# A change to a kernel

A Trainium2 kernel in Tile. Each change is traced through the code before it is run; then its result is given, and at the end why.

## The inputs

From the reference program:

~~~python
D_MODEL = 1024
BATCH = 1
SEQ = 2048
DEPTH = 1
HEAD_DIM = 64
N_ATTN_HEADS = 12
ATTN_WIDTH = N_ATTN_HEADS * HEAD_DIM
N_FOURIER_GROUPS = 4
FOURIER_GROUP_DIM = 64
FOURIER_WIDTH = N_FOURIER_GROUPS * FOURIER_GROUP_DIM
MIX_WIDTH = ATTN_WIDTH + FOURIER_WIDTH
IN_PROJ_WIDTH = 3 * ATTN_WIDTH + FOURIER_WIDTH
DILATED_PATTERNS = ((128, 1), (512, 4), (2048, 16))
N_REL_BUCKETS = 32
REL_MAX_DISTANCE = 1024
D_FF = 2816
CONV_WIDTH = 3
EPS = 1e-6
NEG_INF = -1e30
kernel_name = "hymba_dilated_fnet_convglu_block"
_first_inputs = setup_inputs
_narrow_inputs = setup_inputs
~~~

The reference program's inputs, by name, type and shape:

~~~text
x: float32 [1, 2048, 1024]
norm_mix_gain: float32 [1, 1024]
w_in: float32 [1, 1024, 2560]
attn_out_gain: float32 [1, 768]
rel_bias_table: float32 [32, 12]
fourier_w: float32 [1, 4, 64, 64]
fourier_b: float32 [1, 4, 64]
fourier_out_gain: float32 [1, 256]
w_out: float32 [1, 1024, 1024]
norm_ffn_gain: float32 [1, 1024]
w_gate: float32 [1, 1024, 2816]
w_val: float32 [1, 1024, 2816]
conv_w: float32 [1, 3, 2816]
conv_b: float32 [1, 2816]
w_down: float32 [1, 2816, 1024]
final_norm_gain: float32 [1024]
~~~

## The kernel

This version passes the check below. Parts that the changes do not touch are left out, as marked.

~~~python
import math
from contextlib import ExitStack
import numpy as np
import concourse.bass as bass
import concourse.tile as tile
import concourse.bass_isa as bass_isa
from concourse import mybir
F32 = mybir.dt.float32
F16 = mybir.dt.float16
BF16 = mybir.dt.bfloat16
I32 = mybir.dt.int32
AF = mybir.ActivationFunctionType
OP = mybir.AluOpType
AX = mybir.AxisListType.X
PSUM = bass.MemoryType.PSUM
DRAM = bass.MemoryType.DRAM
S = 2048
D = 1024
NH = 12
HD = 64
NP = NH // 2
KT = D // 128
# ... lines 23 to 26 left out
NK = NF // 2
# ... lines 28 to 30 left out
VW = 2 * (HD + 1)
RW = HD + 2
RESIDUES = (0, 8, 15, 1, 9, 7, 14, 2, 10, 6, 13, 3, 11, 5, 12, 4)
BRANCHES = ((128, 1), (512, 4), (2048, 16))
R_MIX, R_ATT, R_FOU, R_FFN, R_CW, R_CB = 0, 8, 14, 16, 24, 24 + 3 * NF
N_ROWS = R_CB + NF
def _shape_constants():
# ... lines 38 to 42 left out
    for b, (_, d) in enumerate(BRANCHES):
# ... lines 44 to 60 left out
    hi = tw.astype(np.float16)
    lo = (tw - hi.astype(np.float64)).astype(np.float16)
    dft = np.stack([hi, lo], 0).transpose(3, 2, 1, 0, 4).copy()
# ... lines 64 to 66 left out
    for k, m in enumerate((np.cos(a), np.sin(a))):
# ... lines 68 to 76 left out
def sub(ap, off, dims):
    return bass.AP(tensor=ap.tensor, offset=ap.offset + off, ap=dims)
class Staged:
# ... lines 80 to 106 left out
    def split(self, w, c0=0):
        nc, k0 = self.b.nc, 0
        for x, eng in zip(w, (nc.vector, nc.gpsimd) if len(w) > 1 else (nc.gpsimd,)):
            src = self.st[:, k0:k0 + x.shape[2], c0:c0 + x.shape[3]]
            nc.scalar.activation(x[:, 0], src, AF.Copy)
            eng.tensor_tensor(x[:, 1], src, x[:, 0], op=OP.subtract)
            k0 += x.shape[2]
        return w, self.inv
def halves(w):
    return [w[:, :, :4], w[:, :, 4:]]
class Block:
    def __init__(self, tc, io, dbg=None, pairs=NP, stop=None):
        self.tc, self.nc, self.io = tc, tc.nc, io
        self.dbg = dbg or {}
        self.pairs = pairs
# ... lines 122 to 143 left out
    def split(self, hi, lo, src, scale):
        nc = self.nc
        nc.scalar.activation(hi, src, AF.Copy, scale=scale)
        nc.vector.scalar_tensor_tensor(lo, src, scale, hi, op0=OP.mult, op1=OP.subtract)
    def split_w(self, hi, lo, src, scale):
        nc = self.nc
        nc.vector.tensor_scalar(src, src, scale, None, op0=OP.mult)
        nc.scalar.activation(hi, src, AF.Copy)
        nc.gpsimd.tensor_tensor(lo, src, hi, op=OP.subtract)
    def rstd(self, ss, dim, name, unit2=None, width=None):
        nc, sm = self.nc, self.small
        n = ss.shape[-1]
        new = lambda x: sm.tile([128, width or n], F32, name=name + x)[:, :n]
        v = new("_v")
# ... lines 158 to 162 left out
        y = new("_y")
        nc.scalar.activation(y, v, AF.Sqrt)
        r = new("_r")
        nc.vector.reciprocal(r, y)
        t = new("_t")
# ... lines 168 to 172 left out
    def rsqrt(self, r, v, name):
# ... lines 174 to 179 left out
        for _ in range(3):
# ... lines 181 to 183 left out
    def mm3(self, out, lh, ll, rh, rl, first, last):
# ... lines 185 to 187 left out
        t.matmul(out, ll, rh, start=False, stop=last)
    def dma(self, dst, src, **kw):
        return self.nc.sync.dma_start(dst, src, **kw)
    def in_order(self, i0, i1=None):
        last = {}
        for i in self.nc.cur_bb.bb.instructions[i0:i1]:
            if i.engine in last:
                self.tc.add_manual_dep(i, last[i.engine].name, mybir.DependencyInfo(
                    mybir.DependencyClass.NoSync, mybir.DependencyReason.DATA), reason="order")
            last[i.engine] = i
    def run(self):
        tc, nc, io = self.tc, self.nc, self.io
        with ExitStack() as ctx:
# ... lines 201 to 203 left out
            self.attn_d = self.dram.tile([S, AW], F32, name="attn_d")
            self.x2_d = self.dram.tile([S, D], F32, name="x2_d")
            self.wst = ec(self.pool("wst", 2))
            with ExitStack() as mid:
# ... lines 208 to 210 left out
                if self.stop == "attn":
                    nc.sync.dma_start(self.out_ap, self.attn_d[:, :self.pairs * 128])
# ... lines 213 to 215 left out
                self.A0 = self.gc.tile([128, 7, 2, 4, 128], F16, name="A0")
                self.small = ec(self.pool("smB", 3))
                self.h2T = ec(self.pool("h2", 1)).tile([128, 2, KT, S], F16, name="h2T")
# ... lines 219 to 225 left out
    def pool(self, name, bufs, space=None, **kw):
# ... lines 227 to 229 left out
    def gains(self, first):
# ... lines 231 to 251 left out
        for j, (a, b) in enumerate(cuts):
# ... lines 253 to 269 left out
    def to_T(self, rows_of, dst, kt0, kts, gcol, mk, n_t0, n_t):
        nc = self.nc
        for k in range(kts):
            t = mk()
            for j in range(n_t):
                nc.tensor.transpose(t[:, j * 128:(j + 1) * 128], rows_of[j][:, k * 128:(k + 1) * 128], self.eye)
            sl = slice(n_t0 * 128, (n_t0 + n_t) * 128)
            self.split(dst[:, 0, kt0 + k, sl], dst[:, 1, kt0 + k, sl], t[:, :n_t * 128],
                       self.gs[:, gcol + k:gcol + k + 1])
# ... lines 279 to 285 stand in the diff
            hT = tc.alloc_tile_pool(name="hT", bufs=1, side="right", reuse_waits="tile")
            self.hT = hT.tile([128, 2, KT, S], F16, name="hT")
            self.qkp = ec(self.pool("qkp", 1))
            fu = self.fu = tc.alloc_tile_pool(name="fu", bufs=1, reuse_waits="tile")
            pv = tc.alloc_tile_pool(name="pv", bufs=1, side="right", reuse_waits="tile")
            with self.pool("psS", 1, PSUM) as self.ps:
                self.mm_bufs = 8
                self.bias, self.vb = {}, {}
                w1 = self.project(pv)
                for u in self.fourier(self.uT, pv, w1):
                    if u == "rows":
# ... lines 297 to 300 left out
                        self.v_blocks(0, self.order(0)[0])
# ... lines 302 to 306 left out
            self.ps = ec(self.pool("psA", 1, PSUM))
            self.mm_bufs = 2
            self.attention(hT)
    def mmtile(self):
        return self.ps.tile([128, 512], F32, name="mm", bufs=self.mm_bufs)
    def bias_load(self, xr):
        self.hot, tab = [], xr.tile([32, NH], F32, name="tab")
        self.dma(tab, self.io["rel_bias_table"])
        for j in range(3):
# ... lines 316 to 318 left out
            self.hot.append(t)
# ... lines 320 to 327 left out
    def spread_bias(self, p):
        if p < self.pairs:
            self.dma(self.bias_d[p], sub(self.bias_1, p * 6 * 384, [[0, 128], [1, 6 * 384]]))
    def project(self, pv):
        nc, io, sm = self.nc, self.io, self.small
        xr = self.tc.alloc_tile_pool(name="xr", bufs=1, side="right", reuse_waits="tile")
        uT = self.uT = [self.fu.tile([128, 2, S], F16, name=f"uT{j}") for j in range(2)]
        rows, stat, W = {}, {}, {}
        def load(c, js=range(4), queue=nc.sync):
            for j in js:
                rows.setdefault(c, []).append(xr.tile([128, D], F32, name="x", bufs=4))
# ... lines 339 to 345 left out
        def norm(c, js):
            r = self.rstd(stat[c][:, js[0]:js[-1] + 1], D, "xr", width=4)
            for i, j in enumerate(js):
# ... lines 349 to 354 left out
        def fourier_in(c, j):
            o, sl, js = self.mmtile(), slice(c * 512, (c + 1) * 512), slice(j * 128, (j + 1) * 128)
            w = W["f"]
            for k in range(KT):
                self.mm3(o, w[:, 0, k, js], w[:, 1, k, js], self.hT[:, 0, k, sl], self.hT[:, 1, k, sl],
                         k == 0, k == KT - 1)
            return lambda: self.split(uT[j][:, 0, sl], uT[j][:, 1, sl], o, 2.0 ** -19)
# ... lines 362 to 373 left out
        w = pv.tile([128, 2, KT, 256], F16, name="w_v")
# ... lines 375 to 382 left out
                nc.gpsimd.tensor_tensor(wv.st[:, 6:], wv.st[:, 6:], wv.s[:, 0:1, None].to_broadcast([128, 8 - 6, 256]),
                                        op=OP.mult)
            if k == 3:
                nc.scalar.activation(w[:, 0, :6], wv.st[:, :6], AF.Copy, scale=wv.s[:, 0:1])
            if k == 3:
                nc.vector.scalar_tensor_tensor(w[:, 1, :6], wv.st[:, :6], wv.s[:, 0:1], w[:, 0, :6], op0=OP.mult,
                                               op1=OP.subtract)
        nc.scalar.activation(w[:, 0, 6:], wv.st[:, 6:], AF.Copy)
# ... lines 391 to 397 stand in the diff
        def first_f():
            self.finv = self.const.tile([128, 1], F32, name="finv")
            nc.vector.tensor_copy(self.finv, wf.inv)
            wf.split(halves(W["f"]))
        def bound_f():
            W["f"] = xr.tile([128, 2, KT, 256], F16, name="wf")
            wf.bound(W["f"][:, 0]).root()
        def next_load():
            W["1"] = self.staged("w_in", 2 * AW + 256, "w1")
        def next_split():
            W["1"] = W["1"].split(halves(pv.tile([128, 2, KT, 256], F16, name="w_v")))
# ... lines 409 to 437 left out
        qk = None
        out = None
        for c in range(4):
            for a in range(4):
# ... lines 442 to 446 left out
                for fn in hooks.get((c, "V", a), []):
                    fn()
            for j in range(2):
# ... lines 450 to 452 left out
                for fn in hooks.get((c, "U", j), []):
                    fn()
            qk = qk or self.qk_units(0)
            for q in range(16):
                next(qk)()
# ... lines 458 to 460 left out
                for fn in hooks.get((c, "Q", q), []):
# ... lines 462 to 464 left out
    def value_half(self, pv, wv, j, t2, a):
# ... lines 466 to 471 left out
        def products():
            if a == 0:
                self.v_r = pv.tile([128, 2, 4, VW], F16, name="vrow", bufs=2)
                nc.gpsimd.memset(self.v_r[:, :, :, HD:HD + 1], 1.0)
                nc.gpsimd.memset(self.v_r[:, :, :, VW - 1:VW], 0.0)
            keep.append((self.mmtile()[:, :256], self.v_r))
            tok = slice((2 * t2 + a) * 128, (2 * t2 + a + 1) * 128)
# ... lines 479 to 481 left out
        def evacuate():
            o, v = keep[0]
            self.split(v[:, a, :, 0:HD], v[:, a, :, HD + 1:VW - 1], o.rearrange("p (h d) -> p h d", d=HD), 2.0 ** -19)
# ... lines 485 to 507 left out
    def new_wqk(self, i):
        return self.qkp.tile([128, 2, KT, 128], F16, name=f"wqk{i}")
    def qk_scale(self, p):
# ... lines 511 to 514 left out
        al = self.small.tile([128, 4], F32, name="alpha")
        t = al[:, 0:1]
# ... lines 517 to 519 left out
        nc.vector.tensor_scalar(al[:, 1:2], t, -1.0, None, op0=OP.mult)
        nc.vector.tensor_scalar(al[:, 2:3].bitcast(I32), t.bitcast(I32), -1, 254 << 23, op0=OP.mult, op1=OP.add)
        self.al[p] = al
    def qk_split(self, i, new=True):
        w = self.wq[i] = self.new_wqk(i) if new else self.wq[i]
        self.nc.scalar.activation(w[:, 0], self.qk_w[:, i], AF.Copy)
        self.nc.gpsimd.tensor_tensor(w[:, 1], self.qk_w[:, i], w[:, 0], op=OP.subtract)
    def qk_weights(self, p):
        self.qk_load(p)
        for i in range(2):
            self.qk_max(i)
        self.qk_scale(p)
        for i in range(2):
# ... lines 533 to 539 stand in the diff
            if k == 0:
                keep["o"], keep["w"] = self.mmtile(), self.wq[i]
            o, w = keep["o"], keep["w"]
            self.mm3(o, w[:, 0, k], w[:, 1, k], hT[:, 0, k, sl], hT[:, 1, k, sl], k == 0, k == KT - 1)
# ... lines 544 to 568 stand in the diff
        else:
            self.timers.setdefault(self.G + n, []).append(fn)
    def load_bias(self, p, b):
        w, off = (256, 0) if b < 2 else (128, 64)
        t = self.at1.tile([128, 2, w], F32, name=f"bias{b}", bufs=1 + b // 2)
        for h in range(2):
            base, pitch = p * 128 * 6 * 384 + (3 * h + b) * 384 + 127 + off, 6 * 384 - 1
            self.dma(t[:, h], sub(self.bias_d, base, [[pitch, 128], [1, w]]))
        self.bias[p, b] = t
    def scale_bias(self, p, b):
        self.nc.vector.tensor_scalar(self.bias[p, b], self.bias[p, b], self.al[p][:, 2:3], None, op0=OP.mult)
    def v_blocks(self, p, b):
        d = BRANCHES[b][1]
        v = self.vb[p, b] = self.at1.tile([128, 16, 2, VW], F16, name="vb", bufs=2)
        n = S // d // 128
        row = NP * 2 * VW
        for r in range(d) if n > 1 else [0]:
            dims = [[d * row, 128], [128 * d * row, n] if n > 1 else [row, 16], [1, 2 * VW]]
            cnt = n if n > 1 else 16
# ... lines 588 to 594 stand in the diff
        last = n == self.pairs
        if not last:
            at(0, lambda: self.spread_bias(n))
            first = self.order(n)[0] == 1
            times = ((1, 18, 32), (2, 22, 33), (0, 41, 46)) if self.order(p)[0] else ((0, 18, 32), (2, 22, 33), (1, 33, 38) if first else (1, 34, 46))
            for b, load, scale in times:
                at(load, lambda b=b: self.load_bias(n, b))
                at(scale, lambda b=b: self.scale_bias(n, b))
        if n + 1 == self.pairs:
# ... lines 604 to 606 left out
        elif not last:
            at(6, lambda: self.qk_load(n + 1))
            at(21, lambda: self.qk_max(0))
            at(24, lambda: self.qk_max(1))
            at(29, lambda: self.qk_scale(n + 1))
            for i, g in enumerate((34, 41)):
                at(g, lambda i=i: self.qk_split(i))
        g = 0
        for i, b in enumerate(self.order(p)):
            nxt = (p, self.order(p)[i + 1]) if i < 2 else (n, self.order(n)[0])
# ... lines 617 to 622 stand in the diff
                at(mix, lambda q4=q4: self.mix(p - 1, q4, self.nc.gpsimd, 4))
        if last:
            for q4, load, mix, put in ((0, 28, 32, 3), (1, 29, 36, 3), (2, 36, 40, 2), (3, 40, 44, 2)):
                at(load, lambda q4=q4: self.others(p, q4))
                at(mix, lambda q4=q4, put=put: self.mix(p, q4, self.nc.vector if q4 == 3 else self.nc.gpsimd, put))
            at(20, self.m_gains)
            at(37, lambda: [self.m_load(n) for n in range(3)])
            for i, n in enumerate((41, 42, 43)):
# ... lines 631 to 633 left out
    def share(self, p, n):
        if p + 1 == self.pairs:
# ... lines 636 to 638 left out
        return 1 if n < 38 or p + 2 < self.pairs else 0
    def attention(self, hT):
        nc, tc = self.nc, self.tc
        self.timers, self.pipe, self.R0, self.Ro = {}, [], {}, {}
        self.G, self.late = 0, []
        fill = (u for p in range(1, self.pairs) for u in self.qk_units(p))
        for p in range(self.pairs):
            self.plan(p)
            if p + 1 == self.pairs:
                fill = self.fourier
            count = 0
# ... lines 650 to 659 stand in the diff
                            assert next(fill, None) is None
                            hT.release()
                            self.wp = tc.alloc_tile_pool(name="wp", bufs=1, side="right", reuse_waits="tile")
                            self.rows, self.mst, self.mT, self.wo = {}, {}, {}, []
        us = list(self.fourier)
        for i in range(5):
            for fn in self.timers.pop(self.G, []):
                fn()
            n = -(-len(us) // (5 - i))
            self.step(None, None, us[:n])
            us = us[n:]
            self.G += 1
        while self.timers:
            self.G = min(self.timers)
            for fn in self.timers.pop(self.G):
# ... lines 675 to 677 left out
        self.G = None
    def batches(self, p, b):
        at = self.at
        if b == 0:
            for q4 in range(4):
                R = at.tile([128, 4, 2, RW], F32, name="R0", bufs=7)
                groups = []
                for g in range(2):
                    m = 4 * q4 + 2 * g - 1
                    tiles = [(1, 0, m if m >= 0 else "edge"), (1, 0, m + 1)]
                    groups += [(tiles, h, 2 * g, g == 1 and h == 1) for h in range(2)]
                self.R0[p, q4] = R
                yield R, groups, None
        elif b == 1:
            for rho in range(4):
                R = at.tile([128, 4, 2, RW], F32, name="R", bufs=4)
                groups = []
                for g in range(2):
                    tiles = [(4, rho, 2 * g), (4, rho, 2 * g + 1 if g == 0 else "edge")]
                    groups += [(tiles, h, 2 * g, g == 1 and h == 1) for h in range(2)]
                yield R, groups, lambda R=R, rho=rho: self.rows_dma(R, self.acc_d[1], p * S * 2 * RW, 2 * RW, 4, rho,
                                                                    0, slice(0, 3), 3, out=True)
        else:
            for g in range(4):
                R = at.tile([128, 4, 2, RW], F32, name="R", bufs=4)
                tiles = [(16, 4 * g + j, None) for j in range(4)]
                yield R, [(tiles, h, 0, h == 1) for h in range(2)], lambda R=R, g=g: self.dma(
                    sub(self.acc_d[2], p * S * 2 * RW + 4 * g * 2 * RW, [[16 * 2 * RW, 128], [1, 4 * 2 * RW]]),
                    R.rearrange("p t h r -> p (t h r)"))
    def step(self, new, fin, units):
        self.pipe = [(new, fin)] + self.pipe[:4]
        back = lambda n: self.pipe[n][0] if n < len(self.pipe) else None
        if back(4):
            back(4)[5]()
            if self.pipe[4][1]:
                self.pipe[4][1]()
        if back(2):
            back(2)[2]()
        if new:
            new[0]()
        if back(2):
            back(2)[3]()
        for u in units[:1]:
            u()
        if new:
            new[1]()
        if back(3):
            back(3)[4]()
        for u in units[1:]:
            u()
    def others(self, p, q4):
        out = self.Ro[p, q4] = []
        for b in (1, 2):
            o = self.at.tile([128, 4, 2, RW], F32, name=f"Ro{b}", bufs=2)
            self.rows_dma(o, self.acc_d[b], p * S * 2 * RW, 2 * RW, 1, 0, *self.rows0(q4))
            out.append(o)
    def mix(self, p, q4, eng, put):
        Rs = [self.R0.pop((p, q4))] + self.Ro.pop((p, q4))
        e = self.weigh(Rs)
        if put:
            self.after(1, lambda: self.mixed(p, q4, Rs, e, eng, put))
        else:
            self.mixed(p, q4, Rs, e, eng, put)
    def mixed(self, p, q4, Rs, e, eng, put):
# ... lines 742 to 744 left out
        if p + 1 == self.pairs and q4 > 1:
            self.late.append(store)
        elif put:
            self.after(put, store)
        else:
            store()
    def rows0(self, q4):
        return (0, slice(1, 4), 0) if q4 == 0 else (4 * q4 - 1, slice(0, 4), None)
    def rows_dma(self, R, dst, base, row, d, r, m0, full, edge, out=False, w=None):
        w = w or row
        L = S // d
        parts = [(slice(0, 128), full, [[d * row, 128], [128 * d * row, full.stop - full.start], [1, w]],
                  (64 + 128 * m0) * d + r)]
        if edge is not None:
            e = slice(edge, edge + 1)
            parts += [(slice(0, 64), e, [[d * row, 64], [1, w]], r),
                      (slice(64, 128), e, [[d * row, 64], [1, w]], (L - 64) * d + r)]
        for pp, tt, dims, tok in parts:
            v = R[pp, tt]
            v = v.rearrange("p t h r -> p t (h r)") if len(dims) == 3 else v.rearrange("p t h r -> p (t h r)")
            m = sub(dst, base + tok * row, dims)
            if out:
# ... lines 767 to 804 stand in the diff
                nc.vector.tensor_tensor_reduce(s_sb[:, o:o + wd], s_ps[:, o:o + wd], bias[:, h, bc:bc + wd],
                                               alpha[:, 1:2], 3.0e38, OP.add, OP.min, nm)
            keep["p"] = s_sb
        def expo():
            s_sb = keep["p"]
            for j, (o, wd, _, _) in enumerate(plan):
                nm = R[:, t0 + j, h, RW - 1:RW]
                nc.scalar.activation(s_sb[:, o:o + wd], s_sb[:, o:o + wd], AF.Exp, scale=-1.0, bias=nm)
        def turn():
            pt = ps.tile([128, 512], F32, name="pt", bufs=2)
            for o in range(0, tot, 128):
                nc.tensor.transpose(pt[:, o:o + 128], keep["p"][:, o:o + 128], self.eye)
            pT = at.tile([128, 2, 512], F16, name="pT", bufs=2)
# ... lines 818 to 823 left out
        def sums():
            pT = keep["pT"]
            keep["av"] = []
            for j0 in range(0, len(plan), 2):
                av = ps.tile([128, 512], F32, name="av", bufs=2)
                keep["av"].append(av)
                for j in range(2):
                    o, wd, _, pieces = plan[j0 + j]
                    a = j * (HD + 1)
                    for (pp, _, _, blocks) in pieces:
                        for i, n in enumerate(blocks):
                            c = slice(o + i * 128 + pp.start, o + i * 128 + pp.stop)
                            d = av[pp, a:a + HD + 1]
                            self.mm3(d, pT[:, 0, c], pT[:, 1, c], vb[:, n, h, :HD + 1], vb[:, n, h, HD + 1:],
                                     i == 0, i == len(blocks) - 1)
        def rows():
            for i, av in enumerate(keep["av"]):
                dst = R[:, t0 + 2 * i:t0 + 2 * i + 2, h, :HD + 1]
                src = av[:, :2 * (HD + 1)].rearrange("p (j v) -> p j v", j=2)
                if i:
                    nc.vector.tensor_copy(dst, src)
                else:
                    nc.scalar.activation(dst, src, AF.Copy)
        return scores, expo, turn, rest, sums, rows
    def weigh(self, Rs):
        nc, sm = self.nc, self.small
        nm = [R.rearrange("p t h r -> p (t h) r")[:, :, RW - 1] for R in Rs]
# ... lines 851 to 858 left out
    def merge(self, p, Rs, e, eng):
        nc, at, sm = self.nc, self.at, self.small
        V = [R.rearrange("p t h r -> p (t h) r") for R in Rs]
# ... lines 862 to 871 left out
        for i in range(3):
            dst = m if i == 0 else V[i][:, :, :HD]
            eng.tensor_tensor(dst, V[i][:, :, :HD], e[:, i, :, None].to_broadcast([128, 8, HD]), op=OP.mult)
            if i:
                eng.tensor_tensor(m, m, dst, op=OP.add)
        return m
    def channel_load(self, xr):
# ... lines 879 to 883 left out
        for g in range(4):
            q = slice((g % 2) * 64, (g % 2) * 64 + 64)
            self.dma(self.wb[q, g // 2, q], sub(io["fourier_w"], g * 4096, [[64, 64], [1, 64]]))
    def channel_map(self, xr):
# ... lines 888 to 898 left out
        cw = self.fu.tile([128, 2, 2, 2, 128], F16, name="cw")
        self.split(cw[:, 0], cw[:, 1], cwf, s[:, 0:1])
        self.cw, self.cinv = cw, self.const.tile([128, 1], F32, name="cinv")
        nc.vector.tensor_copy(self.cinv, cinv)
    def fourier_tables(self, js):
# ... lines 904 to 906 left out
        for i in js:
            self.tw[i] = self.fu.tile([128, 2, 2, 128], F16, name="tw", bufs=3)
            self.dma(self.tw[i], self.io["c_dft"][:, RESIDUES[i]])
    def fourier(self, uT, pv, w1):
        nc, io, sm = self.nc, self.io, self.small
        fp = self.tc.alloc_tile_pool(name="fg", bufs=1, side="right", reuse_waits="tile")
# ... lines 913 to 918 left out
        nc.vector.tensor_scalar(self.kap[:, 1:2], self.kap[:, 1:2], math.sqrt(S * 64.0), None, op0=OP.mult)
        nc.vector.tensor_scalar(kp, kp, 1.0 / math.sqrt(S * 64.0), None, op0=OP.mult)
        nc.vector.tensor_tensor(self.kap[:, 2:3], kp, kp, op=OP.mult)
        G = fp.tile([128, 16, 256], F32, name="G")
        X = [G[:, r] for r in range(9)]
        Y = [None] + [G[:, 8 + r] for r in range(1, 8)]
# ... lines 925 to 927 left out
        R, zs, gs = RESIDUES, {}, {}
        def channels(i):
            o = zs[i] = self.mmtile()
            ov = o.rearrange("p (k j n) -> p k j n", k=2, j=2)
            tok = slice(R[i], S - 15 + R[i], 16)
            for j in range(2):
                self.mm3(ov[:, :, j], uT[j][:, 0, tok], uT[j][:, 1, tok], cw[:, 0, j], cw[:, 1, j], True, True)
        def parts(i):
            z = fp.tile([128, 2, 768], F16, name="z", bufs=2)
            self.split(z[:, 0, 256:], z[:, 1, 256:], zs[i], 2.0 ** -20)
# ... lines 938 to 945 left out
        def gather(i):
            g, r = gs.pop(i), R[i]
# ... lines 948 to 969 left out
        def w2_split():
            w = [pv.tile([128, 2, 4, 256], F16, name="w_2"),
                 pv.tile([128, 2, KT, 128], F16, name="wo_s").rearrange("p x (k i) n -> p x k (i n)", i=2)]
            w = w2[0].split(w)
# ... lines 974 to 977 left out
        for i in range(-1, 16):
# ... lines 979 to 985 left out
            if i < 1 or i % 2:
                mm, out = vs.pop(0)
                mm()
                todo.append(out)
# ... lines 990 to 1009 left out
        if self.pairs > 1:
            for n, fn in ((6, lambda: self.qk_load(1)), (12, lambda: self.qk_max(0)), (13, lambda: self.qk_max(1)),
                          (14, lambda: self.qk_scale(1)), (15, lambda: self.qk_split(0)), (16, lambda: self.qk_split(1))):
                steps.setdefault(n, []).append(fn)
        for n in range(len(vs)):
# ... lines 1015 to 1018 left out
            for fn in steps.get(n, []):
                fn()
            mm()
            todo.append(out)
            if n == 14:
                self.m_d = [self.dram.tile([128, 2, S], F16, name=f"m_d{k}") for k in range(2)]
                for k in range(2):
                    self.dma(self.m_d[k], self.mT[k])
# ... lines 1027 to 1032 left out
    def dft16(self, fp, X, Y):
# ... lines 1034 to 1038 left out
        c, k1, k3 = math.sqrt(0.5), math.cos(math.pi / 8), math.cos(3 * math.pi / 8)
        free = [fp.tile([128, 2, 768], F16, name="z", bufs=2).rearrange("p a n -> p (a n)").bitcast(F32) for _ in range(2)]
        free = [t[:, i * 256:(i + 1) * 256] for t in free for i in range(3)]
        new = lambda: free.pop(0)
        rows = self.rows16
        def both(u, v):
            o = new()
# ... lines 1046 to 1048 left out
        def ends(s1, C, Sn, s2=None):
            o = new()
# ... lines 1051 to 1053 left out
            free.append(C)
# ... lines 1055 to 1062 left out
        free.append(M3)
        ends(4, C4, S4)
        C2, S2 = new(), new()
# ... lines 1066 to 1075 left out
        g, a, b = new(), new(), new()
        stt(g, O2, c, O0, op0=M, op1=A)
        stt(O0, O2, -c, O0, op0=M, op1=A)
        ts(a, O1, k1, None, op0=M)
        stt(a, O3, k3, a, op0=M, op1=A)
        ts(b, O1, k3, None, op0=M)
        stt(b, O3, -k1, b, op0=M, op1=A)
# ... lines 1083 to 1087 left out
        g, a, b = new(), new(), new()
# ... lines 1089 to 1091 left out
        stt(a, P3, k1, a, op0=M, op1=A)
        ts(b, P1, k1, None, op0=M)
# ... lines 1094 to 1120 left out
    def fourier_turn(self, rows, e):
        nc = self.nc
        for h in range(2):
            for k in range(2):
# ... lines 1125 to 1127 left out
                m = self.mT[k].rearrange("p x (s n) -> p x s n", n=128)[:, :, 8 * h + e:8 * h + e + 7:2]
                self.split(m[:, 0], m[:, 1], t.rearrange("p (s n) -> p s n", n=128), self.gs[:, R_FOU + k:R_FOU + k + 1])
    def out_weights(self, pool, n):
        nc, sm = self.nc, self.small
        if n == 0:
            self.p_d = self.dram.tile([S, D], F32, name="p_d")
            self.wo_d = self.dram.tile([128, 2, KT, D], F16, name="wo_d")
# ... lines 1135 to 1151 left out
        for i in range(4):
            w, c = pool.tile([128, 2, KT, 128], F16, name="wo_s"), n * 512 + i * 128
            st[i // 2].split([w], i % 2 * 128)
# ... lines 1155 to 1157 left out
    def fourier_out(self):
        nc, io = self.nc, self.io
        w, mT, out = [], {}, {}
        order = [14, 15, 12, 13, *range(12)]
        def weights(k):
            w.append(self.new_wqk(k).rearrange("p x k n -> p x (k n)"))
            self.dma(w[k], self.wo_d[:, :, 6 + k])
        def load(i):
            self.dma(slots[i % 4], sub(io["x"], order[i] * 128 * D, [[D, 128], [1, D]]))
        def rows(q):
            mT[q] = self.wp.tile([128, 2, 2, 512], F16, name="fT", bufs=4)
            for k in range(2):
                self.dma(mT[q][:, k], self.m_d[k][:, :, q * 512:(q + 1) * 512])
        def part(i, t, n, k):
            if k == 0:
                out["o"] = self.mmtile()
            o, m = out["o"], mT[t // 4]
            ts_, ns = slice(t % 4 * 128, (t % 4 + 1) * 128), slice(n * 512, (n + 1) * 512)
# ... lines 1176 to 1180 left out
            if n == 1:
                self.after(1, lambda: self.dma(sub(self.p_d, t * 128 * D, [[D, 128], [1, D]]), slots[i % 4]))
                if i + 4 < 16:
                    self.after(3, lambda: load(i + 4))
        weights(0)
        slots = [self.wst.tile([128, KT, 256], F32, name="wst_v").rearrange("p (j k) n -> p j (k n)", j=2) for i in range(2)]
        slots = [x[:, j] for x in slots for j in range(2)]
# ... lines 1188 to 1195 left out
        for i, t in enumerate(order):
# ... lines 1197 to 1199 left out
    def wo_load(self, k):
        w = self.wp.tile([128, 2, 2, 512], F16, name="fT", bufs=4).rearrange("p x k n -> p x (k n)") if k == 5 else self.wp.tile([128, 2, D], F16, name=f"wo{k}")
        self.dma(w, self.wo_d[:, :, k])
        self.wo.append(w)
    def runs(self, i):
        return [(slice(0, 128), 128 * i - 64)] if i else [(slice(0, 64), 0), (slice(64, 128), S - 64)]
    def tok_dma(self, t, i, dst, w, out=False, queue=None):
        for pp, r0 in self.runs(i):
            d = sub(dst, r0 * w, [[w, pp.stop - pp.start], [1, w]])
# ... lines 1209 to 1226 left out
    def m_turn(self, n):
        self.mT[n] = self.wp.tile([128, 2, 6, 128], F16, name="mT", bufs=3)
# ... lines 1229 to 1247 left out
    def out_proj(self):
# ... lines 1249 to 1251 left out
        with ExitStack() as ctx:
            ec = ctx.enter_context
            op = ec(self.pool("op", 1))
            ps = ec(self.pool("psB", 1, PSUM))
            w, xs, os, hs, st = self.wo, {}, {}, {}, {}
# ... lines 1257 to 1273 left out
            def h_norm(n, r):
                hs[n] = h = op.tile([128, D], F32, name="h2", bufs=2)
# ... lines 1276 to 1324 left out
    def glu(self):
# ... lines 1326 to 1334 left out
        with ExitStack() as ctx:
# ... lines 1336 to 1338 left out
            ps = self.psC = ec(self.pool("psC", 1, PSUM))
# ... lines 1340 to 1345 left out
            def prod(n, a, b, first=True, last=True, again=False, halves=None):
                for cs in ((0,), (1,)) if halves else ((0, 1),):
                    n = halves[cs[0]] if halves else n
                    for k in range(4):
                        for (x, y) in ((0, 0), (0, 1), (1, 0)):
                            for c in cs:
                                sl = slice(c * 512, (c + 1) * 512)
# ... lines 1353 to 1356 left out
            add, sub_ = OP.add, OP.subtract
# ... lines 1358 to 1360 left out
            for j in range(NF):
# ... lines 1362 to 1457 left out
                for c in range(2):
                    sl = slice(c * 512, (c + 1) * 512)
# ... lines 1460 to 1465 left out
    def h_sums(self, ga, B, which, spare):
# ... lines 1467 to 1471 left out
        x, y, lo = {"T1T2": ("12", "11", (("T1", g), ("T2", v))), "T3": ("22", "12", (("T3", v),)),
# ... lines 1473 to 1536 left out
    def parts(self, dst, src):
        hi, lo = [dst[:, :, x].rearrange("p s k n -> p s (k n)") for x in range(2)]
        self.nc.scalar.activation(hi, src, AF.Copy)
        self.nc.gpsimd.tensor_tensor(lo, src, hi, op=OP.subtract)
# ... lines 1541 to 1546 left out
    def gate(self, j, t, gt, cw, a, b, now=True):
        nc = self.nc
        stt = nc.vector.scalar_tensor_tensor
        nc.scalar.activation(t[:, a:b], gt[:, a:b], AF.Identity, scale=cw[:, 1:2],
                             bias=self.vec[:, R_CB + j:R_CB + j + 1])
# ... lines 1552 to 1562 left out
    def glu_act(self, go, j, gt, val, inv):
        t = go.tile([128, S], F32, name="act", bufs=2)
        self.gate(j, t, gt, self.conv_w(j, inv), 0, S, False)
        def rest():
            self.nc.scalar.activation(t, t, AF.Silu)
            yield
            for x in (1, 0):
                hs = slice(x * S // 2, (x + 1) * S // 2)
# ... lines 1571 to 1589 left out
    def down_parts(self, k, f, o, b12):
        for d, src in ((o[:, 0], f[:, 0]), (b12, f[:, 1]), (o[:, 1:3], f[:, 2:])):
            if d is None:
                continue
            hi, lo = (d[:, 0], d[:, 1]) if len(d.shape) == 3 else (d[:, :, 0], d[:, :, 1])
# ... lines 1595 to 1601 left out
    def down_first(self):
# ... lines 1603 to 1616 left out
        _, ap = self.pow2(am[:, :NK], 0, "amx", NK)
# ... lines 1618 to 1624 left out
    def down(self):
        tc, nc, io, sm = self.tc, self.nc, self.io, self.small
        with ExitStack() as ctx:
            ec = ctx.enter_context
            dp = ec(self.pool("dp", 1))
            ps = ec(self.pool("psD", 1, PSUM))
            bank = lambda: ps.tile([128, 512], F32, name="d", bufs=8)
            half = self.half
            other = lambda: dp.tile([128, 512], F32, name="other", bufs=2)
# ... lines 1634 to 1795 left out
            def last(t, x, p):
                lo, hi = slice(0, 512), slice(512, 1024)
# ... lines 1798 to 1800 left out
                add = lambda d, v: nc.gpsimd.tensor_tensor(d, d, v, op=OP.add)
# ... lines 1802 to 1870 left out
~~~

## The check

Each version is built for the chip and then run in the instruction-level simulator with its race detector on. The run must end, and the outputs must be finite and agree with the reference within bounds. A version can fail by a data race, a semaphore race, a deadlock, NaN or inf, wrong values, a read of memory that it has not written, or a refusal by the build. The simulator fills memory that was never written with NaN and refuses most reads of bytes that still belong to an earlier tile. Tile gives a tile its slot at its first write; tiles of one tag take their slots in the order in which the code first writes them, while other ready work may be reordered; a deadlock over slots is found when the kernel is built.

## Change 1, to the kernel above

~~~diff
--- before.py
+++ after.py
@@ -279,7 +279,7 @@
     def mixer(self):
         tc, nc, io = self.tc, self.nc, self.io
         self.v_d = self.dram.tile([S, NP, 2 * VW], F16, name="v_d")
-        self.qk, self.al, self.G = {}, {}, None
+        self.qk, self.ks, self.al, self.G = {}, {}, {}, None
         self.acc_d = [None] + [self.dram.tile([NP, S, 2 * RW], F32, name=f"acc_d{b}") for b in (1, 2)]
         with ExitStack() as ctx:
             ec = ctx.enter_context
@@ -391,7 +391,7 @@
         nc.gpsimd.tensor_tensor(w[:, 1, 6:], wv.st[:, 6:], w[:, 0, 6:], op=OP.subtract)
         squares(0, (2, 3))
         norm(0, (2, 3))
-        self.mT = [self.qkp.tile([128, 2, S], F16, name=n, bufs=2) for n in ("Tq", "Kd")]
+        self.mT = [self.qkp.tile([128, 2, S], F16, name=n, bufs=b) for n, b in (("q", 2), ("k1", 1))]
         hooks = {}
         def at(c, part, i, *fns):
             hooks.setdefault((c, part, i), []).extend(fns)
@@ -533,7 +533,6 @@
             self.qk_split(i)
     def qk_units(self, p):
         qp, hT = self.qkp, self.hT
-        new = lambda name, *dims: qp.tile([128, *dims, S], F16, name=name, bufs=2)
         keep = {}
         def part(c, i, k):
             sl = slice(c * 512, (c + 1) * 512)
@@ -544,25 +543,20 @@
             if k < KT - 1:
                 return
             if c == 0:
-                if i == 0:
-                    self.qk[p] = [new("Tq", 2)]
-                else:
-                    self.qk[p] += [new("Kd", 2), new("Kl")]
-            hi = qp.tile([128, 512], F16, name="qkh", bufs=2)
-            lo = qp.tile([128, 512], F16, name="qkl", bufs=2) if i == 0 else self.qk[p][2][:, sl]
-            self.split(hi, lo, o, 2.0 ** -19)
-            a, b = slice(0, 64), slice(64, 128)
-            dst = self.qk[p][i]
-            src = lo if i == 0 else hi
-            def put():
-                self.dma(dst[a, 0, sl], hi[a])
-                self.dma(dst[b, 1, sl], hi[b])
-                self.dma(dst[b, 0, sl], src[a])
-                self.dma(dst[a, 1, sl], src[b])
-            self.after(1, put)
+                t = qp.tile([128, 2, S], F16, name="qk"[i], bufs=2 - i)
+                self.qk[p] = self.qk.get(p, []) + [t]
+            t = self.qk[p][i]
+            self.split(t[:, 0, sl], t[:, 1, sl], o, 2.0 ** -19)
         for i, c in ([(i, c) for c in range(4) for i in range(2)] if p == 0 else [(i, c) for i in range(2) for c in range(4)]):
             for k in range(KT):
                 yield lambda c=c, i=i, k=k: part(c, i, k)
+    def sub_keys(self, p, b, c):
+        d = BRANCHES[b][1]
+        if c == 0:
+            self.ks[p, b] = self.qkp.tile([128, 2, d, S // d], F16, name=f"k{b}")
+        n = 512 // d
+        src = self.qk[p][1][:, :, c * 512:(c + 1) * 512].rearrange("p x (i r) -> p x r i", r=d)
+        self.nc.gpsimd.tensor_copy(self.ks[p, b][:, :, :, c * n:(c + 1) * n], src)
     def after(self, n, fn):
         if self.G is None:
             fn()
@@ -588,7 +582,7 @@
             self.dma(v[:, r * n:r * n + cnt].rearrange("p n h d -> p n (h d)"),
                      sub(self.v_d, p * 2 * VW + r * row, dims))
     def order(self, p):
-        return (1, 2, 0) if p + 2 >= self.pairs else (0, 1, 2)
+        return (1, 2, 0) if p + 1 >= self.pairs else (0, 1, 2)
     def plan(self, p):
         at = lambda n, fn: self.timers.setdefault(40 * p + n, []).append(fn)
         n = p + 1
@@ -617,6 +611,14 @@
             if nxt[0] < self.pairs:
                 at(g + 4, lambda nxt=nxt: self.v_blocks(*nxt))
             g += 8 if b == 2 else 16
+        if self.order(p)[0] == 0:
+            for c in range(4):
+                at(1 + c, lambda c=c: self.sub_keys(p, 1, c))
+                at(8 + c, lambda c=c: self.sub_keys(p, 2, c))
+        if not last and self.order(n)[0]:
+            for c, g in enumerate((34, 35, 36, 39)):
+                at(g, lambda c=c: self.sub_keys(n, 1, c))
+                at(40 + c, lambda c=c: self.sub_keys(n, 2, c))
         if p:
             for q4, load, mix in ((0, 4, 7), (1, 5, 10), (2, 11, 14), (3, 14, 17)):
                 at(load, lambda q4=q4: self.others(p - 1, q4))
@@ -650,10 +652,12 @@
             for b in self.order(p):
                 for R, groups, fin in self.batches(p, b):
                     for tiles, h, t0, done in groups:
+                        if h == 0:
+                            two = {}
                         for fn in self.timers.pop(self.G, []):
                             fn()
                         us = [u for u in (next(fill, None) for _ in range(self.share(p, count))) if u]
-                        self.step(self.group(p, h, b, tiles, R, t0), fin if done else None, us)
+                        self.step(self.group(p, h, b, tiles, R, t0, two), fin if done else None, us)
                         self.G += 1
                         count += 1
                         if p + 2 == self.pairs and count == 38:
@@ -767,38 +771,45 @@
                 self.dma(m, v)
             else:
                 self.dma(v, m)
-    def group(self, p, h, b, tiles, R, t0):
+    def group(self, p, h, b, tiles, R, t0, two):
         nc, at, ps = self.nc, self.at, self.ps
         d = BRANCHES[b][1]
         L = S // d
         nk = L // 128
-        hs = slice(h * 64, h * 64 + 64)
         def seq(r, j0, n):
             return slice(r + j0 * d, r + (j0 + n - 1) * d + 1, d)
+        def sub_(r, j0, n):
+            return r, slice(j0, j0 + n)
         plan, o = [], 0
         for (_, r, m) in tiles:
             if m is None:
-                plan.append((o, 128, 0, [(slice(0, 128), seq(r, 0, 128), seq(r, 0, 128), [r])]))
+                plan.append((o, 128, 0, [(slice(0, 128), seq(r, 0, 128), sub_(r, 0, 128), [r])]))
                 o += 128
             elif m == "edge":
                 plan.append((o, 128, 64,
-                             [(slice(0, 64), seq(r, 0, 64), seq(r, 0, 128), [r * nk]),
-                              (slice(64, 128), seq(r, L - 64, 64), seq(r, L - 128, 128), [r * nk + nk - 1])]))
+                             [(slice(0, 64), seq(r, 0, 64), sub_(r, 0, 128), [r * nk]),
+                              (slice(64, 128), seq(r, L - 64, 64), sub_(r, L - 128, 128), [r * nk + nk - 1])]))
                 o += 128
             else:
                 plan.append((o, 256, 0,
-                             [(slice(0, 128), seq(r, 64 + 128 * m, 128), seq(r, 128 * m, 256),
+                             [(slice(0, 128), seq(r, 64 + 128 * m, 128), sub_(r, 128 * m, 256),
                                [r * nk + m, r * nk + m + 1])]))
                 o += 256
         tot = plan[-1][0] + plan[-1][1]
-        (Tq, Kd, Kl), alpha, bias, vb = self.qk[p], self.al[p], self.bias[p, b], self.vb[p, b]
+        q, alpha, bias, vb = self.qk[p][0], self.al[p], self.bias[p, b], self.vb[p, b]
         keep = {}
         def scores():
-            s_ps = ps.tile([128, 512], F32, name="s", bufs=2)
-            for (o, wd, _, pieces) in plan:
-                for (pp, qs, ks, _) in pieces:
-                    nc.tensor.matmul(s_ps[pp, o:o + wd], Tq[:, h, qs], Kd[:, h, ks], start=True, stop=False)
-                    nc.tensor.matmul(s_ps[pp, o:o + wd], Tq[hs, h, qs], Kl[hs, ks], start=False, stop=True)
+            if h == 0:
+                for i in range(2):
+                    two[i] = ps.tile([128, 512], F32, name="s", bufs=2)
+                k = self.qk[p][1].rearrange("p x (r s) -> p x r s", r=1) if b == 0 else self.ks[p, b]
+                for (o, wd, _, pieces) in plan:
+                    for n, (x, y) in enumerate(((0, 0), (0, 1), (1, 0))):
+                        for i in range(2):
+                            hs = slice(i * 64, i * 64 + 64)
+                            for (pp, qs, (r, ks), _) in pieces:
+                                nc.tensor.matmul(two[i][pp, o:o + wd], q[hs, x, qs], k[hs, y, r, ks], start=n == 0, stop=n == 2)
+            s_ps = two[h]
             s_sb = at.tile([128, 512], F32, name="s_sb", bufs=3)
             for j, (o, wd, bc, _) in enumerate(plan):
                 nm = R[:, t0 + j, h, RW - 1:RW]
~~~

### Trace

1. The hunks, in order.
   - `mixer`: adds the dict `self.ks`.
   - `project`: the two `mT` tiles change tag from Tq/Kd to "q" (bufs 2) and "k1" (bufs 1).
   - `qk_units`: drops Tq, Kd, Kl, qkh, qkl and the placing DMAs. `split` now writes straight into a [128, 2, S] tile, tag "q" or "k".
   - `sub_keys`: new; GpSimd copies into tags "k1" and "k2".
   - `order`: (1, 2, 0) now holds for p = 5 only.
   - `plan`: new timers for `sub_keys`.
   - `attention`: a dict `two` per head pair.
   - `group`/`scores`: the h = 0 call issues both heads' matmuls, as three K=64 products each, into two "s" banks.

2. Arithmetic of the scores. The old tiles stacked hi and lo of one head over 128 partitions, so one K=128 matmul gave two products and Kl gave the third. The new terms `((0, 0), (0, 1), (1, 0))` are hi·hi, hi·lo and lo·hi with the same 2^-19 scaling, so the sum keeps the same three products. Heads sit at partitions 0-63 and 64-127 of `o`, which `hs` selects.

3. Indices of the keys. For d = 4, `sub_keys` views 512 tokens as `(i r)` with r = 4, n = 128, and writes columns c*128..c*128+127 of [128, 2, 4, 512]. Token c*512 + 4i + r lands at [r, c*128 + i], the subsequence position. For d = 16, n = 32 and the tile is [128, 2, 16, 128]. Readers: b = 1 edge, `sub_(r, L - 128, 128)` is 384..511; b = 1, m = 1 is 128..383; b = 2 is 0..127 with r = 4g + j up to 15. For b = 0 the view has r = 1, the tiles carry r = 0, and m = 14 reads 1792..2047. All in range. The source strides and destination have three free dims in fp16 SBUF, and GpSimd `tensor_copy` touches no PSUM.

4. PSUM. Could one group's start clear another's bits? The Trainium skill on PSUM says a first matmul clears its bank on the quadrants it writes. Per plan entry all three terms finish before the next entry starts. An edge entry's two pieces lie in quadrants 0-1 and 2-3. Heads interleave, but `two[0]` and `two[1]` are two tiles, hence two banks. The same page warns that different row tiles must not write one bank at once: i = 0 (rows 0-63) writes only `two[0]`, i = 1 only `two[1]`. When a slot returns, its `tensor_tensor_reduce` reads have been waited for, so the earlier matmuls are complete. That closes.

5. Slots of "s", bufs 2. At h = 0 both slots are taken; their previous readers are the DVE reductions issued at the two preceding steps. Those need the earlier matmuls, `bias` and `alpha`, and slots of `s_sb` and `R` that work issued earlier frees, so no loop of waits forms. The h = 1 call finds `two[1]` filled: groups always come h = 0 then h = 1, and `two = {}` is made at each h = 0 and passed by argument.

6. Tag "q", two slots. First writes: q of pair 0 in `project`, `mT[0]` in `fourier_turn`, then q of pair 1 in attention 0. `mT[0]` is read by the DMA to `m_d` at n == 14, before attention. Pair p+1's q later replaces pair p-1's, last read at step 39 of p-1. Free.

7. Tag "k", one slot. Does pair p+1 overwrite keys still needed? Units per pair are 64, q first; k's first write is at unit 39. Part of `share` is left out. At two units a step, starting aligned, unit 39 comes at step 19. Readers of pair p's k are b = 0 (steps 0-15) and `sub_keys` at 1-4 and 8-11, all issued earlier for order (0, 1, 2). Even a different pace would be constrained by the q tag's two slots in the passing version. For p = 5 nothing follows. This also explains why p = 4 moved to (0, 1, 2).

8. Tags "k1" and "k2", one slot each. "k1": `mT[1]` is drained to `m_d` before attention; ks[0,1] is written at G 1-4, read at 16-31. ks[1,1] is written from G 41, after 31. ks[5,1] is written at p = 4 steps 34, 35, 36, 39; ks[4,1]'s last reader is step 31, and the first use is G 200. "k2": ks[p,2] is written at 8-11, after step 39 of p-1; ks[5,2] at G 200-203, after G 199, read from G 216. No slot is taken early.

9. Are the source keys there? For p = 5, the assertion at count 38 means all of pair 5's units are issued by step 37, so block 3 exists at 39. Block 2 ends at unit 55, eight units before the end: at one or two a step this is step 29 to 33, before 36. Blocks 0 and 1 are earlier still. For pairs 0-4 the keys are complete before step 0 or, for pair 0, in `project`.

10. Consequences of `order`. Plan 4 now takes ((0,18,32), (2,22,33), (1,33,38)): bias1 is reloaded at 33, after its last scores at 31, scaled at 38, used at G 200. Plan 3 takes (1, 34, 46): scaled at p = 4 step 6, used at 16. `v_blocks(5, 1)` at step 36 follows the sums of step 31, issued at 34. `others(4, 0)` at G 204 follows the b = 2 `fin` of G 199, issued in step 203. R0 of pair 4 at steps 0-15 with pair 3's mixing at 7-17 is the pattern of pairs 1-3, seven slots serving both.

11. Space and removed ordering. The changed qkp tags go from 16+16+8+2+2 = 44 KiB to 16+8+8+8 = 40 KiB per partition. The removed DMAs held only their own dependencies; `scores` now depends on the split and on the GpSimd copies, which Tile tracks through the tiles. The dropped outer `hs` could matter only in `turn`/`rest` lines left out; the printed users define their own.

12. Weighing. No printed line yields a wrong index, early slot reuse or bank clash. The riskiest new access is the single "k" slot, closed by the b = 0 reads ending at step 15 against a first write near step 19. Next is the paired-head PSUM use, closed by the separate banks. The forecast is a pass, with the hidden pace of `share` as the remaining doubt.

Verdict before the run: it passes the check (chance of passing: 83 in 100).

### Result

The version passed the check. It also gave the right result on a Trainium2 chip.

## Why change 1 passed

A near version deadlocked:

~~~text
DeadlockException: Deadlock detected!
Tile Kd_4185 (needed by I-4191, InstDMACopy from kernel.py::190) is waiting for a slot of tag 'Kd' (without tag= or offset=, a tile's tag is its name) of pool 'qkp' (bufs=1); all of that tag's slots are held by Kd_669.
Tile qkh_4547 (needed by I-4549, InstActivation from kernel.py::146) is waiting for a slot of tag 'qkh' (without tag= or offset=, a tile's tag is its name) of pool 'qkp' (bufs=2); all of that tag's slots are held by qkh_4187, qkh_4361.
If the tiles on a line above must be live at the same time, raise bufs= for their tag or give some of them another tag.
  line 1871, in kernel: with tile.TileContext(nc) as tc:
~~~

From that version to this one (the hunks that bear on the fault; 5 others are left out):

~~~diff
--- before.py
+++ after.py
@@ -545,27 +544,18 @@
                 return
             if c == 0:
-                if i == 0:
-                    self.qk[p] = [new("Tq", 2)]
-                else:
-                    self.qk[p] += [new("Kd", 1), new("Kl", 1)]
-            hi = qp.tile([128, 512], F16, name="qkh", bufs=2)
-            lo = qp.tile([128, 512], F16, name="qkl", bufs=2)
-            self.split(hi, lo, o, 2.0 ** -19)
-            a, b = slice(0, 64), slice(64, 128)
-            def put():
-                if i == 0:
-                    q = self.qk[p][0]
-                    sets = ((q, hi, lo),)
-                else:
-                    sets = ((self.qk[p][1], hi, hi), (self.qk[p][2], lo, lo))
-                for dst, own, other in sets:
-                    self.dma(dst[a, 0, sl], own[a])
-                    self.dma(dst[b, 1, sl], own[b])
-                    self.dma(dst[b, 0, sl], other[a])
-                    self.dma(dst[a, 1, sl], other[b])
-            self.after(1, put)
+                t = qp.tile([128, 2, S], F16, name="qk"[i], bufs=2 - i)
+                self.qk[p] = self.qk.get(p, []) + [t]
+            t = self.qk[p][i]
+            self.split(t[:, 0, sl], t[:, 1, sl], o, 2.0 ** -19)
         for i, c in ([(i, c) for c in range(4) for i in range(2)] if p == 0 else [(i, c) for i in range(2) for c in range(4)]):
             for k in range(KT):
                 yield lambda c=c, i=i, k=k: part(c, i, k)
+    def sub_keys(self, p, b, c):
+        d = BRANCHES[b][1]
+        if c == 0:
+            self.ks[p, b] = self.qkp.tile([128, 2, d, S // d], F16, name=f"k{b}")
+        n = 512 // d
+        src = self.qk[p][1][:, :, c * 512:(c + 1) * 512].rearrange("p x (i r) -> p x r i", r=d)
+        self.nc.gpsimd.tensor_copy(self.ks[p, b][:, :, :, c * n:(c + 1) * n], src)
     def after(self, n, fn):
         if self.G is None:
@@ -622,4 +612,12 @@
                 at(g + 4, lambda nxt=nxt: self.v_blocks(*nxt))
             g += 8 if b == 2 else 16
+        if self.order(p)[0] == 0:
+            for c in range(4):
+                at(1 + c, lambda c=c: self.sub_keys(p, 1, c))
+                at(8 + c, lambda c=c: self.sub_keys(p, 2, c))
+        if not last and self.order(n)[0]:
+            for c, g in enumerate((34, 35, 36, 39)):
+                at(g, lambda c=c: self.sub_keys(n, 1, c))
+                at(40 + c, lambda c=c: self.sub_keys(n, 2, c))
         if p:
             for q4, load, mix in ((0, 4, 7), (1, 5, 10), (2, 11, 14), (3, 14, 17)):
@@ -779,28 +779,36 @@
         def seq(r, j0, n):
             return slice(r + j0 * d, r + (j0 + n - 1) * d + 1, d)
+        def sub_(r, j0, n):
+            return r, slice(j0, j0 + n)
         plan, o = [], 0
         for (_, r, m) in tiles:
             if m is None:
-                plan.append((o, 128, 0, [(slice(0, 128), seq(r, 0, 128), seq(r, 0, 128), [r])]))
+                plan.append((o, 128, 0, [(slice(0, 128), seq(r, 0, 128), sub_(r, 0, 128), [r])]))
                 o += 128
             elif m == "edge":
                 plan.append((o, 128, 64,
-                             [(slice(0, 64), seq(r, 0, 64), seq(r, 0, 128), [r * nk]),
-                              (slice(64, 128), seq(r, L - 64, 64), seq(r, L - 128, 128), [r * nk + nk - 1])]))
+                             [(slice(0, 64), seq(r, 0, 64), sub_(r, 0, 128), [r * nk]),
+                              (slice(64, 128), seq(r, L - 64, 64), sub_(r, L - 128, 128), [r * nk + nk - 1])]))
                 o += 128
             else:
                 plan.append((o, 256, 0,
-                             [(slice(0, 128), seq(r, 64 + 128 * m, 128), seq(r, 128 * m, 256),
+                             [(slice(0, 128), seq(r, 64 + 128 * m, 128), sub_(r, 128 * m, 256),
                                [r * nk + m, r * nk + m + 1])]))
                 o += 256
         tot = plan[-1][0] + plan[-1][1]
-        (Tq, Kd, Kl), alpha, bias, vb = self.qk[p], self.al[p], self.bias[p, b], self.vb[p, b]
+        q, alpha, bias, vb = self.qk[p][0], self.al[p], self.bias[p, b], self.vb[p, b]
         keep = {}
         def scores():
-            s_ps = ps.tile([128, 512], F32, name="s", bufs=2)
-            for (o, wd, _, pieces) in plan:
-                for (pp, qs, ks, _) in pieces:
-                    nc.tensor.matmul(s_ps[pp, o:o + wd], Tq[:, h, qs], Kd[:, h, ks], start=True, stop=False)
-                    nc.tensor.matmul(s_ps[pp, o:o + wd], Tq[:, h, qs], Kl[:, h, ks], start=False, stop=True)
+            if h == 0:
+                for i in range(2):
+                    two[i] = ps.tile([128, 512], F32, name="s", bufs=2)
+                k = self.qk[p][1].rearrange("p x (r s) -> p x r s", r=1) if b == 0 else self.ks[p, b]
+                for (o, wd, _, pieces) in plan:
+                    for n, (x, y) in enumerate(((0, 0), (0, 1), (1, 0))):
+                        for i in range(2):
+                            hs = slice(i * 64, i * 64 + 64)
+                            for (pp, qs, (r, ks), _) in pieces:
+                                nc.tensor.matmul(two[i][pp, o:o + wd], q[hs, x, qs], k[hs, y, r, ks], start=n == 0, stop=n == 2)
+            s_ps = two[h]
             s_sb = at.tile([128, 512], F32, name="s_sb", bufs=3)
             for j, (o, wd, bc, _) in enumerate(plan):
~~~

The weak place is the single slot of tag "k", `bufs=2 - i`: the next pair's keys are written while this pair's attention is still being issued. In the passing version only branch 0 reads that tile directly (`if b == 0 else self.ks[p, b]`), and with the `h == 0` guard its last matmuls come at step 14. `sub_keys` has read it by step 11 and copied it to k1 and k2. The next pair's first key write is unit 39 of its 64, so the slot is free in time (the pace lines of `share` are partly left out).

The near version also had one Kd slot, but all three branches read Kd and Kl, to step 39. Its message shows the wait for that slot: Kd_4185, needed by a DMA copy, waits for the slot held by Kd_669. Likely Kd_669 is pair 0's tile, with branch 1 or 2 scores still to be issued. The second line follows: qkh_4187 and qkh_4361 are the sources of placing DMAs that cannot run, so qkh_4547 gets no slot. Likely later work then waits behind that activation, I-4549, before the scores that would free Kd_669; the message does not print this last link. The rule that fits the message: when all of a tag's slots are held, one holder must be releasable without work that waits behind the next tile's first write.

The kernel before the change was protected by `bufs=2` for Kd and Kl.

The trace in hindsight. Step 7 decided it, and its cause is the real one.

False counts: steps 7 and 12 end branch 0's key reads at "step 15"; only h = 0 calls issue matmuls, so the last is 14. For the same reason step 8's "last reader is step 31" is 30, and "step 39" in steps 6 and 8 is 38. Step 2's "The old tiles stacked hi and lo" holds for Tq; Kd held hi twice. None changes the order.

Step 7's "two units a step, starting aligned" is a guess over left-out lines of `share`: the five pairs' 320 units fall in 198 steps, about 1.6 a step. The passing run settles that doubt for this build, and the chip run gave the right result.

To carry over. When a tag that is refilled during a software-pipelined loop drops to one slot, list every later reader of the old tile in issue order, and check that the last comes before the new tile's first write; copying the data to other tags moves that last read.
